# A change to a kernel

A Trainium2 kernel in raw Bass. Each change is traced through the code before it is run; then its result is given, and at the end why.

## The inputs

From the reference program:

~~~python
D_MODEL = 1024
BATCH = 1
SEQ = 512
DEPTH = 2
CHUNK = 64
N_META = 16
Q_BLOCK = 128
HEAD_DIM = 64
DIFF_WIDTH = D_MODEL // 2
FOX_WIDTH = D_MODEL - DIFF_WIDTH
DIFF_HEADS = DIFF_WIDTH // (2 * HEAD_DIM)
FOX_HEADS = FOX_WIDTH // HEAD_DIM
ROT_DIM = HEAD_DIM // 4
ROPE_THETA = 500000.0
RMS_EPS = 1e-6
SUBLN_EPS = 1e-5
COL_SIZES = (DIFF_WIDTH, DIFF_WIDTH, DIFF_WIDTH, DIFF_WIDTH,
             FOX_WIDTH, FOX_WIDTH, FOX_WIDTH, FOX_HEADS, FOX_WIDTH)
D_IN = 4 * DIFF_WIDTH + 4 * FOX_WIDTH + FOX_HEADS
DEPTH_2 = 1
MEM_LEN = 256
NSA_HEADS = 8
NSA_KV_HEADS = 2
NSA_GROUP = NSA_HEADS // NSA_KV_HEADS
SB_HEADS = 8
MIX_WIDTH = (NSA_HEADS + SB_HEADS) * HEAD_DIM
CMP_LEN = 32
CMP_STRIDE = 16
CMP_HIDDEN = 256
SEL_BLOCK = 64
SEL_TOPK = 16
WINDOW = 512
ROT_DIM_2 = HEAD_DIM // 4
MEM_HEADS = 4
D_FF = 2816
NORM_EPS = 1e-6
NEG = -1e30
FORCE_SCORE = 1e4
KV_W = NSA_KV_HEADS * HEAD_DIM
IN_COLS = sum(IN_SPLITS)
_drawn_inputs = setup_inputs
def setup_inputs(seed=0):
    out = dict(first_inputs(seed))
    for name, value in second_inputs(seed + 1).items():
        if name != "x":
            out[name + "_2"] = value
    return out
def setup_inputs(seed=0):
    import zlib
    import numpy as np
    out = dict(_drawn_inputs(seed))
    spreads = {}
    factors = {'forget_bias': 3.593,
     'subln_gain': 5.716,
     'nsa_q_norm_2': 8.0,
     'nsa_kc_norm_2': 8.0,
     'nsa_ks_norm_2': 8.0,
     'nsa_kw_norm_2': 8.0,
     'cmp_pos_k_2': 8.0,
     'cmp_pos_v_2': 3.254,
     'mem_x_norm_2': 8.0,
     'mem_kv_norm_2': 8.0,
     'mem_q_norm_2': 8.0,
     'mem_k_norm_2': 8.0,
     'ffn2_norm_2': 3.24}
    for name, (base, spread) in spreads.items():
        noise = np.random.default_rng([zlib.crc32(name.encode()), seed]).standard_normal(out[name].shape)
        drawn = base * np.exp(spread * noise) if base else spread * noise
        out[name] = __import__('jax').numpy.asarray(drawn.astype(out[name].dtype))
    for name, factor in factors.items():
        out[name] = (out[name] * factor).astype(out[name].dtype)
    return out
~~~

## The kernel

This version passes the check below. Parts that the changes do not touch are left out, as marked.

~~~python
import math
from contextlib import ExitStack
import numpy as np
import concourse.bass as bass
from concourse import mybir
F32 = mybir.dt.float32
F32R = mybir.dt.float32r
I32 = mybir.dt.int32
ALU = mybir.AluOpType
ACT = mybir.ActivationFunctionType
AX = mybir.AxisListType
D = 1024
T = 512
M = 16
L = M + T
# ... lines 16 to 53 left out
CHUNKS = chunk_list()
CHUNK = {key: i for i, (key, _, _) in enumerate(CHUNKS)}
# ... lines 56 to 82 left out
class Signal:
    counting = True
    def __init__(self, sem):
        self.sem, self.n, self.at = sem, 0, Values()
    def __call__(self, *key):
# ... lines 88 to 92 left out
        return self.sem, 1
    def __getitem__(self, key):
        return self.sem, self.at[key if isinstance(key, tuple) else (key,)]
    def now(self):
        return self.sem, self.n
# ... lines 98 to 103 left out
class Waits:
    def __init__(self, e):
        self.e, self.seen = e, {}
    def wait_ge(self, sem, value):
        if value > self.seen.get(sem, 0):
            self.e.wait_ge(sem, value)
            self.seen[sem] = value
def program(nc, wstream, xT, memT, pos, const, param, out):
    offs = [0]
    for _, n, _ in CHUNKS:
        offs.append(offs[-1] + 128 * n)
    ctx = ExitStack()
    with ctx:
        def sem(name):
            return ctx.enter_context(nc.semaphore(name))
        def signal(name):
# ... lines 120 to 138 stand in the diff
        swap.close()
        xh = sb("xh", [128, KT, L], F32R)
        xl = sb("xl", [128, KT, L], F32R)
        raw = [sb(f"raw{i}", [128, CW]) for i in range(2)]
        wh = [sb(f"wh{i}", [128, CW], F32R) for i in range(2)]
        wl = [sb(f"wl{i}", [128, CW], F32R) for i in range(2)]
        cst = sb("cst", [128, NC1 - NC0])
        xm = sb("xm", [128, KT, 48], F32R)
        identR = sb("identR", [128, 128], F32R)
        maskR = sb("maskR", [128, 200], F32R)
# ... lines 149 to 154 stand in the diff
        rst = sb("rst", [128, L])
        tmpn = sb("tmpn", [128, 2, L])
        nm = sb("nm", [128, 8])
        rs = sb("rs", [128, 4, 8])
        rr = sb("rr", [128, 2, 8])
        osb, fin = tmpn, xb
        PS = ctx.enter_context(nc.psum_tensor("ps", [128, 8 * 512], F32))
        one = ExitStack()
        swap = ExitStack()
        xh1, xl1 = (sb(n, [128, KT, L], F32R, at=swap) for n in ("xh1", "xl1"))
        swap.close()
# ... lines 166 to 181 left out
        cos2, sin2 = cs[:, 0, :], cs[:, 1, :]
# ... lines 183 to 231 left out
        def C(name, a=None, b=None):
            lo, hi = CONST[name]
            t, base = (cst2, NC1) if lo >= NC1 else (cst, NC0)
            return t[:, lo - base:hi - base] if a is None else t[:, lo - base + a:lo - base + b]
# ... lines 236 to 245 left out
        def claim(on, b, n, *until):
            for k in range(b, b + n):
                for s in freed[k]:
                    on.wait_ge(*s)
                freed[k] = until
            return PS[:, 512 * b:512 * (b + n)]
        def split_cols(ap, halves, m):
            return ap.rearrange("p (a b) -> p a b", a=halves)[:, :, 0:m]
        def three(ap, halves):
            return ap.rearrange("p (a b) -> p a b", a=halves)
        slot_user = {}
        for i, (key, _, whole) in enumerate(CHUNKS):
            slot_user[i] = (whole, key)
        def load_weights(e, on, first, last):
            for c in range(first, last):
                if c >= 2:
                    was_split, was = slot_user[c - 2]
                    if was_split:
                        on.wait_ge(*w_hi[PART[was]])
                        on.wait_ge(*w_lo[PART[was]])
                    else:
                        on.wait_ge(*tile[was])
                n = CHUNKS[c][1]
                src = wstream[offs[c]:offs[c + 1]].rearrange("(p n) -> p n", p=128)
                e.dma_start(raw[c % 2][:, 0:n], src).then_inc(d_raw[c % 2], 16)
        def split_hi(e, on, p):
# ... lines 272 to 278 left out
            e.activation(wh[p % 2][:, 0:n], raw[c % 2][:, 0:n], ACT.Copy).then_inc(*w_hi(p))
        def split_lo(e, on, p):
# ... lines 281 to 284 left out
            on.wait_ge(*w_hi[p])
# ... lines 286 to 291 left out
        def early_tile(e, on, key, o, n, x_hi_of, x_lo_of, src, between=None):
# ... lines 293 to 296 left out
            on.wait_ge(*w_hi[p])
# ... lines 298 to 308 left out
        def feature_tile(e, on, key, o, n, c0, x, src=None, nk=KT, col=None, last=True):
# ... lines 310 to 312 left out
            halves = 2 if n > 512 else 1
            m = n // halves
            on.wait_ge(*w_hi[p])
# ... lines 316 to 327 left out
        def part_of_tile(e, on, key, o, half, lo, hi, x, c0, src):
# ... lines 329 to 331 left out
            on.wait_ge(*w_hi[p])
# ... lines 333 to 342 left out
        def norm_pe(e, on, st, n, halves, k0, a0, extra=None):
# ... lines 344 to 347 left out
            for j, (slot, s) in enumerate(a0):
                on.wait_ge(*s)
                for i in range(halves):
                    e.matmul(o[:, i, :], C("mean"), scratch[:, slot, i * m:i * m + m], start=j == 0,
                             stop=j == len(a0) - 1).then_inc(*sums(st, j, i))
        def norm_act_scale(e, on, st, n, halves, k0, last, r):
            o = split_cols(PS[:, 512 * k0:512 * (k0 + halves)], halves, n // halves)
            on.wait_ge(*sums[st, last, halves - 1])
            e.activation(three(r, halves), o, ACT.Ln, bias=1e-6).then_inc(*a_one(st, "ln"))
            on.wait_ge(*a_one[st, "ln"])
            e.activation(r, r, ACT.Exp, scale=-0.5).then_inc(*a_one(st, "scale"))
        def gained_hi(e, on, st, k, src, gain, dh, *ready):
            for s in ready:
                on.wait_ge(*s)
            e.activation(dh, src, ACT.Copy, scale=gain).then_inc(*x_hi(st, k))
        def gained_lo(e, on, st, k, src, gain, dh, dl):
            on.wait_ge(*x_hi[st, k])
            e.scalar_tensor_tensor(dl, src, gain, dh.bitcast(F32), ALU.mult, ALU.subtract).then_inc(*v_lo(st, k))
        def turned_scale_pe(e, on, st, firsts, r, of=(0, 2, 4, 6)):
# ... lines 367 to 370 left out
            m.then_inc(*one_mm("rt", st))
        def turned_scale_dve(e, on, st, n, dst):
            on.wait_ge(*one_mm["rt", st])
# ... lines 374 to 376 left out
        bank, turns = {}, {}
        def pair(key, of=(0, 2, 4, 6)):
            turns[of] = turns.get(of, -1) + 1
            bank[key] = of[turns[of] % len(of)]
            return bank[key]
        def next_pair(b, of=(0, 2, 4, 6)):
            turns[of] = of.index(b) - 1
        def out_of(key, n):
            halves = 2 if n > 512 else 1
            b = bank[key]
            return split_cols(PS[:, 512 * b:512 * (b + halves)], halves, n // halves)
        def summed_at(st):
            return 3 if st == "mix" else 2
        def square(e, on, st, k, src, ready, free):
# ... lines 391 to 393 left out
            e.activation(scratch[:, k % 2 if k else summed_at(st), 0:n], src, ACT.Square).then_inc(*sq(st, k))
        def slot_free(st, k, first):
            return first[k] if k < 3 else [acc[st, k - 2]]
        def add_square(e, on, st, k, n):
            if 0 < k < KT - 1:
                on.wait_ge(*sq[st, k])
# ... lines 400 to 402 left out
                e.tensor_tensor(total, total, scratch[:, k % 2, 0:n], ALU.add).then_inc(*acc(st, k))
        SUMMED = lambda st: [(summed_at(st), acc[st, KT - 2]), (1, sq[st, KT - 1])]
        def shape(l, kind):
# ... lines 406 to 427 stand in the diff
            on.wait_ge(*v_out[key])
# ... lines 429 to 437 stand in the diff
            else:
                on.wait_ge(*p_one["clear", l, 0])
                for j in range(2):
                    e.tensor_tensor(QA[64 * j:64 * j + 64, 2 * c + j, c0:c0 + n], u[64 * j:64 * j + 64],
                                    v[64 * j:64 * j + 64], ALU.add).then_inc(*roped(*key, "add", j))
# ... lines 443 to 451 left out
        def token_pe(e, on, v, l, ncols, x, firsts, until, src=None, of=tuple(range(8))):
            th, tl = src or (xh, xl)
            outs = []
            for half in range(2):
                p = PART[v, l, half]
                hh, ll = wh[p % 2], wl[p % 2]
                on.wait_ge(*w_hi[p])
                on.wait_ge(*w_lo[p])
                for i, a in enumerate(firsts):
                    if half == 0:
                        outs.append(claim(on, pair((v, l, i), of), 1, *until(i))[:, 0:ncols])
                    if i == 0 and v in META_VALUES:
                        on.wait_ge(*v_one["meta rows", l])
# ... lines 465 to 479 left out
                    if i == len(firsts) - 1:
                        r.then_inc(*tile(v, l, half))
                    elif half:
                        r.then_inc(*rows(v, l, i))
# ... lines 484 to 489 left out
        def proj_pe(e, on, l):
            st = "n%d" % l
            for j, (kind, c) in enumerate(FEATS):
                key = (kind, l, c)
                n, c0 = shape(l, kind)
                claim(on, pair(key), 2, v_out[key])
                if l == 0 and j < 2:
                    early_tile(e, on, key, out_of(key, n), n, lambda k: x_hi[st, k], lambda k: v_lo[st, k], X[l],
                               (lambda: norm_pe(e, on, st, L, 2, pair(st), SUMMED(st))) if j else None)
                else:
                    feature_tile(e, on, key, out_of(key, n), n, c0, normed(st), X[l])
                if l and j == 0:
                    norm_pe(e, on, st, L, 2, pair(st), SUMMED(st))
                if j == 2:
# ... lines 504 to 512 stand in the diff
                    pass
            for _ in token_pe(e, on, "vb1", l, 264, normed(st), starts, lambda i: (v_out["vb1", l, i],), X[l]):
                pass
            next_pair(0)
            for c in range(8):
                key = ("gate", l, c)
                n, c0 = shape(l, "gate")
                claim(on, pair(key), 2, v_out[key])
                feature_tile(e, on, key, out_of(key, n), n, c0, normed(st), X[l])
                if c == 0:
# ... lines 523 to 528 left out
                    r.then_inc(*one_mm("forget", l))
        def lambda_pe(e, on):
            for l in range(2):
                ps = claim(on, pair(("lam", l)), 2, a_one["lam", l])
                on.wait_ge(*v_one["lam", l, 1])
                e.matmul(ps[:, 0:2], C("mean"), small[:, 8 * l:8 * l + 2], start=True, stop=True).then_inc(
# ... lines 535 to 546 left out
        def last_values_dve(e, on, l):
            for i in (0, 2, 4):
                n = 128 if i else 16
                on.wait_ge(*p_one["clear"])
# ... lines 551 to 554 left out
        def proj_act(e, on, l):
# ... lines 556 to 560 left out
            for j, (kind, c) in enumerate(FEATS):
                if l == 0 and j == 10:
                    for q in range(2):
                        b = 8 * q
                        on.wait_ge(*one_mm["lam", q])
# ... lines 566 to 569 left out
            for c in range(2):
                v = "va%d" % c
                split_hi(e, on, PART[v, l, 0] + 2)
                for i in (1, 3):
                    on.wait_ge(*token_done(v, l, i, 5))
                    on.wait_ge(*v_one["rt", st])
                    e.activation(VA[:, i, 256 * c:256 * c + 256], token_out(v, l, i, 256), ACT.Copy,
                                 scale=rT[:, i:i + 1]).then_inc(*a_out(v, l, i))
# ... lines 578 to 585 left out
            for c in range(8):
# ... lines 587 to 590 left out
                e.activation(G[:, c, c0:c0 + n], G[:, c, c0:c0 + n], ACT.Silu).then_inc(*a_out(*key))
# ... lines 592 to 595 left out
        def proj_dve(e, on, l):
# ... lines 597 to 599 left out
            for j, (kind, c) in enumerate(FEATS):
                key = (kind, l, c)
                n, c0 = shape(l, kind)
                halves = 2 if n > 512 else 1
                o, r = out_of(key, n), three(rst[:, c0:c0 + n], halves)
                on.wait_ge(*tile[key])
                if kind[0] == "d":
                    i = 4 * (kind == "dk") + c
# ... lines 608 to 614 stand in the diff
                                           ALU.mult, ALU.mult).then_inc(*v_out(*key))
                elif kind == "fq":
                    on.wait_ge(*p_one["clear", l, 1])
                    for q in (0, 64):
                        w = e.scalar_tensor_tensor(three(QB[q:q + 64, 2 * c + q // 64, c0:c0 + n], halves),
                                                   o[q:q + 64, :, :], 0.125, r[q:q + 64, :, :], ALU.mult, ALU.mult)
                    w.then_inc(*v_out(*key))
                else:
                    e.tensor_tensor(three(KB[:, c, :], 2), o, r, ALU.mult).then_inc(*v_out(*key))
                if j and FEATS[j - 1][0][0] == "d":
                    rope_dve(e, on, (FEATS[j - 1][0], l, FEATS[j - 1][1]))
                if j == 3:
                    turned_scale_dve(e, on, st, 5, rT)
                    on.wait_ge(*x_hi[st, KT - 1])
                    on.wait_ge(*v_lo[st, KT - 1])
                    on.wait_ge(*p_one["meta rows"])
                    e.tensor_copy(xm[:, :, 0:16], X[l][0][:, :, 0:16].bitcast(F32))
                    e.tensor_copy(xm[:, :, 32:48], X[l][1][:, :, 0:16].bitcast(F32)).then_inc(*v_one("meta rows", l))
            if l == 0:
                lambda_dve(e, on)
            for c in range(2):
                v = "va%d" % c
                for i in (0, 2, 4):
                    n = 16 if i == 0 else 128
                    on.wait_ge(*p_one["clear"])
# ... lines 640 to 643 left out
            for i in range(5):
# ... lines 645 to 647 left out
                on.wait_ge(*p_one["clear"])
# ... lines 649 to 658 left out
            def gate(c):
                key = ("gate", l, c)
                n, c0 = shape(l, "gate")
                halves = 2 if n > 512 else 1
# ... lines 663 to 667 left out
            on.wait_ge(*one_mm["forget", l])
# ... lines 669 to 676 left out
        def lambda_products(e, on):
            on.wait_ge(d_par, 16)
            on.wait_ge(*v_one["clear"])
# ... lines 680 to 696 left out
        def proj_pool(e, on, l):
            st = "n%d" % l
            if l:
                on.wait_ge(*tile["wout", 0, 7])
                for q, Q in enumerate(Q_of[l]):
                    e.memset(Q[:, :, :], 0.0).then_inc(*p_one("clear", l, q))
# ... lines 703 to 726 left out
        class Plan:
# ... lines 728 to 777 left out
            def slot_read(self, u):
                was = u - 4 * len(self.sets)
# ... lines 780 to 785 left out
            def bank(self, u):
# ... lines 787 to 951 left out
        def head_shape(key):
            kind, l, i = key
            nq = 16 if i < 0 else 128
# ... lines 955 to 967 left out
        def end_pe(e, on, plan, key, k):
# ... lines 969 to 975 left out
            elif (key[0], k) in (("diff", 4), ("fox", 1), ("mem", 1), ("nsa1", 4)):
                ntile = 2 if key[0] == "mem" else 4
                nq = head_shape(key)[3] if key[0] in ("diff", "fox") else 128
                f, _ = place(key)
# ... lines 980 to 985 left out
        def end_act(e, on, plan, key, k):
# ... lines 987 to 993 left out
            elif key[0] == "diff" and k == 0:
                _, _, i, nq, _ = head_shape(key)
# ... lines 996 to 1002 left out
            elif key[0] == "diff" and k == 2:
                _, _, i, nq, _ = head_shape(key)
# ... lines 1005 to 1009 left out
            elif (key[0], k) in (("diff", 5), ("fox", 2), ("mem", 2), ("nsa1", 5)):
                ntile = 2 if key[0] == "mem" else 4
                nq = head_shape(key)[3] if key[0] in ("diff", "fox") else 128
                dh, _, c0 = ends_in(key)
                t0 = 4 if key[0] == "fox" else 0
                f, _ = place(key)
# ... lines 1016 to 1019 left out
        def end_dve(e, on, plan, key, k):
# ... lines 1021 to 1035 left out
            if kind == "diff":
                _, l, i, nq, c0 = head_shape(key)
# ... lines 1038 to 1067 left out
            if kind in ("fox", "mem"):
                heads, ntile, hd = (8, 4, 64) if kind == "fox" else (4, 2, 64)
                nq, c0 = head_shape(key)[3:] if kind == "fox" else (128, M + 128 * key[1])
# ... lines 1071 to 1105 left out
        def end_low(e, on, key, signal_):
            ntile = 2 if key[0] == "mem" else 4
            nq = head_shape(key)[3] if key[0] in ("diff", "fox") else 128
            dh, dl, c0 = ends_in(key)
            t0 = 4 if key[0] == "fox" else 0
            f, _ = place(key)
# ... lines 1112 to 1115 left out
        def meta_pe(e, on, key, k):
            _, kind, l = key
# ... lines 1118 to 1148 left out
        def meta_dve(e, on, key, k):
            _, kind, l = key
# ... lines 1151 to 1153 left out
            def was():
# ... lines 1155 to 1186 left out
        def layer_plan(l):
# ... lines 1188 to 1199 left out
            for kind, i, m in [(kind, i, m + q) for kind, i, m in pairs for q in range(2)]:
# ... lines 1201 to 1204 left out
                was = [(v_end, (kind, l, i - 2, "recip" if fox else "q0"))] if i >= 2 else []
                mask = causalR if fox else chunkR
                first = min(n, 400)
# ... lines 1208 to 1220 left out
                units.append(Unit(
# ... lines 1222 to 1228 left out
                    first=m == (0 if fox else 1), last=m == 7, out_bank=out_at[key]))
# ... lines 1230 to 1236 left out
        def residual_pe(e, on, name, x, n, c0, put, src=None):
# ... lines 1238 to 1267 left out
        def wout_act(e, on, l):
            n, c0 = shape(l, "out")
            st = "n1" if l == 0 else "fin"
            for c in range(KT):
                split_hi(e, on, PART["wout", l, c] + 2)
                src = h[:, c, c0:c0 + n]
                dh, _, gain = next_of(l, c)
# ... lines 1275 to 1281 left out
        def wout_dve(e, on, l):
            n, c0 = shape(l, "out")
            st = "n1" if l == 0 else "fin"
            for c in range(KT):
                key = ("wout", l, c)
                halves = 2 if n > 512 else 1
# ... lines 1288 to 1293 left out
                if l and c:
# ... lines 1295 to 1297 left out
                    e.tensor_tensor(scratch[:, 3, 0:T], scratch[:, 3, 0:T], xb[:, c % 2, 0:T], ALU.add).then_inc(
# ... lines 1299 to 1303 left out
        def final_pe(e, on):
# ... lines 1305 to 1307 left out
            e.matmul(ps, C("mean"), scratch[:, 3, 0:T], start=True, stop=True).then_inc(*one_mm("gain"))
# ... lines 1309 to 1314 left out
        def final_dve(e, on):
            r = rst[:, 0:T]
            on.wait_ge(*one_mm["gain"])
            on.wait_ge(*a_one["fin", "scale"])
            e.tensor_tensor(r2, PS[:, 512 * bank["gain"]:512 * bank["gain"] + T], r, ALU.mult).then_inc(*v_one("r2", 0))
# ... lines 1320 to 1323 left out
        def ffn_pe(e, on, st):
# ... lines 1325 to 1335 left out
            for m in range(KT):
                ps = claim(on, pair((st, "d", m)), 1, v_out[st, "half", m])
                for q, (f0, nf) in enumerate(((0, 8), (8, 8), (16, 6))):
                    p = PART[st + "d", m, q]
                    hh, ll = wh[p % 2], wl[p % 2]
                    on.wait_ge(*w_hi[p])
                    on.wait_ge(*w_lo[p])
                    for kk in range(nf):
                        f = f0 + kk
                        on.wait_ge(*x_hi[st, "act", f])
# ... lines 1346 to 1349 left out
        def ffn_act(e, on, st):
# ... lines 1351 to 1358 left out
            for f in range(FT):
# ... lines 1360 to 1362 left out
                e.activation(xb[:, f % 2, 0:T], xb[:, f % 2, 0:T], ACT.Silu).then_inc(*a_out(st, "silu", f))
# ... lines 1364 to 1366 left out
                e.activation(aH[:, f, :], tmpn[:, f % 2, 0:T], ACT.Copy).then_inc(*x_hi(st, "act", f))
# ... lines 1368 to 1377 left out
        def ffn_dve(e, on, st):
# ... lines 1379 to 1381 left out
            for f in range(FT):
                b = bank[st, f]
                on.wait_ge(*tile[st + "g", f])
                e.tensor_tensor(xb[:, f % 2, 0:T], PS[:, 512 * b:512 * b + 512], r, ALU.mult).then_inc(
                    *v_out(st, "gate", f))
                on.wait_ge(*a_out[st, "silu", f])
                on.wait_ge(*tile[st + "u", f])
                if f >= 2:
                    on.wait_ge(*x_hi[st, "act", f - 2])
# ... lines 1391 to 1393 left out
                if st == "ffn1" and f < KT:
                    on.wait_ge(*sq["gain", f])
# ... lines 1396 to 1398 left out
            for m in range(KT):
                b = bank[st, "d", m]
                half = xb[:, m % 2, 0:T]
                on.wait_ge(*tile[st + "d", m, 2])
                e.scalar_tensor_tensor(half, PS[:, 512 * b:512 * b + 512], 0.5, r, ALU.mult, ALU.mult).then_inc(
                    *v_out(st, "half", m))
                on.wait_ge(*v_out[st, "half", m])
                e.tensor_tensor(h[:, m, M:L], h[:, m, M:L], half, ALU.add).then_inc(*v_out(st, "d", m))
# ... lines 1407 to 1409 left out
        def ffn_pool(e, on, st):
            aH, aL = (aH1, aL1) if st == "ffn1" else (aH2, aL2)
            for f in range(FT):
                split_lo(e, on, PART[st + "g", f] + 2)
                split_lo(e, on, PART[st + "u", f] + 2)
                on.wait_ge(*x_hi[st, "act", f])
# ... lines 1416 to 1431 left out
        def rotary_dve(e, on):
            ang, kk_, mm_ = scratch[:, 0, 0:T], scratch[:, 1, 0:T], scratch[:, 3, 0:T]
# ... lines 1434 to 1440 left out
            then(e.tensor_scalar(ang, ang, C("freq"), None, ALU.mult, ALU.bypass))
            yield
            for unit in (4096.0, 1.0):
                then(e.tensor_scalar(kk_, ang, float(np.float32(1.0 / (TWO_PI * unit))), MAGIC, ALU.mult, ALU.add))
                then(e.tensor_scalar(kk_, kk_, -MAGIC, None, ALU.add, ALU.bypass))
                for v in pieces(TWO_PI * unit):
                    then(e.scalar_tensor_tensor(ang, kk_, -v, ang, ALU.mult, ALU.add))
                    yield
            e.tensor_scalar(ang, ang, math.pi, -math.pi, ALU.min, ALU.max).then_inc(*v_one("angles"))
            on.wait_ge(*v_one.now())
            then(e.scalar_tensor_tensor(mm_, ang, -1.0, ang, ALU.mult, ALU.max))
            e.tensor_scalar(mm_, mm_, -1.0, math.pi / 2, ALU.mult, ALU.add).then_inc(*v_one("shifted"))
            yield
        def rotary_act(e, on):
            on.wait_ge(*v_one["angles"])
            e.activation(sin2, scratch[:, 0, 0:T], ACT.Sin).then_inc(*a_one("sin"))
            on.wait_ge(*v_one["shifted"])
            e.activation(cos2, scratch[:, 3, 0:T], ACT.Sin).then_inc(*a_one("cos"))
# ... lines 1459 to 1464 stand in the diff
        def head_gain(key):
            return {"nq": gq8, "mq": gmq8, "mk": P_("g_mk")}.get(key[0]) if key[0] != "nk" else \
                P_("g_ks") if key[1] == 0 else P_("g_kw")
        def xb_read(on, key):
            if key == ("mq", 1):
                on.wait_ge(*v_out["mk", 1, "put"])
# ... lines 1471 to 1477 stand in the diff
                return 256, xb[:, 0, 256 * c:256 * c + 256], scratch[:, 3, 256 * c:256 * c + 256]
            if kind == "mq":
                return T, xb[:, 1 - c, 0:T], scratch[:, c, 0:T]
            return T, xb[:, NORMED.index(key) % 2, 0:T], scratch[:, 3, 0:T]
        def head_out_dve(e, on, key, r):
            n, x_, _ = head_cols(key)
            on.wait_ge(*tile[key])
            xb_read(on, key)
            e.tensor_tensor(x_, PS[:, 512 * bank[key]:512 * bank[key] + n], r, ALU.mult).then_inc(*v_out(*key))
        def head_square_act(e, on, key, free):
            n, x_, s = head_cols(key)
# ... lines 1489 to 1491 left out
            e.activation(s, x_, ACT.Square).then_inc(*sq(*key))
        def head_norm_pe(e, on, key, of):
            n, _, s = head_cols(key)
            ps = claim(on, pair(("norm",) + key, of), 1, a_one[("mean",) + key])
            on.wait_ge(*sq[key])
            e.matmul(ps[:, 0:n], C("blk"), s, start=True, stop=True).then_inc(*sums(*key))
        def head_norm_act(e, on, key):
            n, _, s = head_cols(key)
            b = bank[("norm",) + key]
            on.wait_ge(*sums[key])
            e.activation(s, PS[:, 512 * b:512 * b + n], ACT.Ln, bias=1e-6).then_inc(*a_one("mean", *key))
            on.wait_ge(*a_one.now())
            e.activation(s, s, ACT.Exp, scale=-0.5).then_inc(*a_one("scale", *key))
        def head_norm_dve(e, on, key):
            n, x_, s = head_cols(key)
# ... lines 1507 to 1517 stand in the diff
                c = key[1]
                if key[0] == "nq":
                    found.append((a, b, [QN[a:b, 2 * c + g, :]], [QN[a_:b_, 2 * c + g, :]]))
# ... lines 1521 to 1524 left out
        def head_rope_dve(e, on, key):
            n, x_, _ = head_cols(key)
            u, v = scratch[:, 0, 0:n], scratch[:, 1, 0:n]
            i = NORMED.index(key)
            if i:
                on.wait_ge(*a_out[NORMED[i - 1] + ("high", 1)])
                on.wait_ge(*roped[NORMED[i - 1] + ("low",)])
            on.wait_ge(*x_norm[key])
# ... lines 1533 to 1541 stand in the diff
            u = scratch[:, 0, 0:head_cols(key)[0]]
            for g, (p0, p1, highs, lows) in enumerate(highs_lows(key)):
                on.wait_ge(*a_out[key + ("high", g)])
                on.wait_ge(*roped[key + ("add",)])
                for j, dst in enumerate(lows):
                    r = e.tensor_tensor(dst, u[p0:p1, :], highs[0].bitcast(F32), ALU.subtract)
            r.then_inc(*roped(*key, "low"))
        def head_rope_act(e, on, key):
            n, _, _ = head_cols(key)
            on.wait_ge(*roped[key + ("add",)])
            for g, (p0, p1, highs, lows) in enumerate(highs_lows(key)):
                for dst in highs:
                    r = e.activation(dst, scratch[p0:p1, 0, 0:n], ACT.Copy)
# ... lines 1555 to 1561 stand in the diff
        def hooks_dve(e, on, j, between=None):
            for what, key in hooks(j):
                if what == "norm":
                    head_norm_dve(e, on, key)
# ... lines 1566 to 1597 left out
        def mix_act(e, on):
# ... lines 1599 to 1612 left out
            def gates_out(v, i):
                ps = token_out("nv", v, i, 264)
                on.wait_ge(*token_done("nv", v, i, 4))
                if v:
                    on.wait_ge(*v_out["nv", v, i])
# ... lines 1618 to 1634 left out
            e.activation(strictR, C("strictT"), ACT.Copy).then_inc(*a_one("strict"))
            for c in range(4):
                split_hi(e, on, PART["ks", c] + 2)
        def mix_dve(e, on):
# ... lines 1639 to 1645 left out
            for s in range(2):
# ... lines 1647 to 1655 left out
                on.wait_ge(*p_one["y"])
# ... lines 1657 to 1686 left out
            def values_out(v, i):
                src = token_out("nv", v, i, 256).rearrange("p (a b d) -> p a b d", a=2, b=2)
                on.wait_ge(*token_done("nv", v, i, 4))
                on.wait_ge(*v_one["zeros"])
                e.tensor_scalar(VSB[:, i, 2 * (v - 1):2 * (v - 1) + 2, 0:4:3, :], src, rT[:, i:i + 1], None,
                                ALU.mult, ALU.bypass).then_inc(*v_out("nv", v, i))
# ... lines 1693 to 1707 left out
            on.wait_ge(*a_out["nv", 2, 3])
# ... lines 1709 to 1715 left out
        def mix_pool(e, on):
            on.wait_ge(*tile["ffn1d", 7, 2])
            e.memset(Y[0][:, :, 64:66, :], 0.0)
            e.memset(Y[1][:, :, 64:66, :], 0.0).then_inc(*p_one("y"))
# ... lines 1720 to 1734 left out
        x_ = kcx[:, 0:64]
# ... lines 1736 to 1846 left out
        def compressed_dve(e, on, i, k):
            S3 = three(PS[:, 512 * ONE_BANK:512 * ONE_BANK + 256], 8)
            P3, mx = three(scratch[:, 0, 0:256], 8), small[:, 32:40]
            def was():
# ... lines 1851 to 1875 left out
        def nsa_end_dve(e, on, plan, key, k):
# ... lines 1877 to 1879 left out
            def was():
# ... lines 1881 to 2008 left out
                    e.tensor_scalar(sp, o, 0.0, None, ALU.max, ALU.bypass).then_inc(*v_out("sb", "max", a, j))
# ... lines 2010 to 2019 left out
                    e.tensor_tensor(sp, sp, Ab[:, u, j, 0:n], ALU.add).then_inc(*v_out("sb", "sp", a, j))
# ... lines 2021 to 2029 left out
                        e.tensor_copy(RT[:, u, 384:512], sp).then_inc(*v_out("sb", "rt", a, 3))
# ... lines 2031 to 2036 left out
        def sb_pool(e, on):
            for t_ in range(4):
                f, _ = place(("sb", t_))
# ... lines 2040 to 2131 left out
        def memory_dve(e, on):
            on.wait_ge(*pv["sb", 7])
            e.memset(QM[:, :, :], 0.0).then_inc(*v_one("qm"))
            for c in range(KT):
                key = ("wout2", c)
                on.wait_ge(*tile[key])
                e.tensor_tensor(h[:, c, M:L], h[:, c, M:L], PS[:, 512 * bank[key]:512 * bank[key] + T], ALU.add).then_inc(
# ... lines 2139 to 2141 left out
                for k in (2 * c - 2, 2 * c - 1) if 1 <= c < 5 else ():
                    gained_lo(e, on, "memkv", k, hm[:, k, :], P_("g_memkv", k, k + 1), mh[:, k, :], ml[:, k, :])
                    if k:
                        on.wait_ge(*sq["mem", k])
# ... lines 2146 to 2154 left out
            for c in range(2):
                head_norm_dve(e, on, ("mk", c))
                on.wait_ge(*x_norm["mk", c])
                e.tensor_copy(KM[:, c, :], head_cols(("mk", c))[1]).then_inc(*v_out("mk", c, "put"))
            head_out_dve(e, on, ("mq", 1), rst[:, 0:T])
            for c in range(2):
# ... lines 2161 to 2163 left out
                on.wait_ge(*x_norm["mq", c])
# ... lines 2165 to 2168 left out
                r.then_inc(*v_out("mq", c, "put"))
# ... lines 2170 to 2224 left out
        def scalar(e, on):
# ... lines 2226 to 2235 left out
            e.activation(maskR[:, :], xb[:, 0, 128:328], ACT.Copy).then_inc(*a_one("ident"))
# ... lines 2237 to 2246 left out
        def vector(e, on):
# ... lines 2248 to 2250 left out
            e.memset(small[:, 0:64], 0.0).then_inc(*v_one("clear"))
            on.wait_ge(d_gain, 16)
            on.wait_ge(*v_one["clear"])
# ... lines 2254 to 2267 left out
            sb_dve(e, on)
            memory_dve(e, on)
            ffn_dve(e, on, "ffn2")
        def gpsimd(e, on):
# ... lines 2272 to 2277 stand in the diff
            split_lo(e, on, 3)
            e.memset(NCh[:, :].bitcast(F32), 0.0)
            e.memset(LF[:, :, :], 0.0).then_inc(*p_one("clear"))
            for l in range(2):
                proj_pool(e, on, l)
                attention_pool(e, on, plans[l])
                parts_pool(e, on, ("wout", l, 0), ("wout", l, 7))
            ffn_pool(e, on, "ffn1")
            mix_pool(e, on)
            attention_pool(e, on, plans["nsa"])
# ... lines 2288 to 2293 stand in the diff
            load_weights(e, on, 0, 1)
            for i in range(1, 4):
                e.dma_start(h[:, 2 * i:2 * i + 2, :], xT[:, 2 * i:2 * i + 2, :]).then_inc(d_x[i], 16)
            load_weights(e, on, 1, 2)
# ... lines 2298 to 2310 stand in the diff
            load_weights(e, on, CHUNK["wout2", 2], len(CHUNKS))
            for m in range(KT):
                on.wait_ge(*v_out["ffn2", "d", m])
                e.dma_start(out[:, m, :], h[:, m, M:L]).then_inc(d_out, 16)
# ... lines 2315 to 2330 left out
        def _(e):
            tensor(e, Waits(e))
        @block.scalar
        def _(e):
            scalar(e, Waits(e))
        @block.vector
        def _(e):
            vector(e, Waits(e))
        @block.gpsimd
        def _(e):
            gpsimd(e, Waits(e))
        @block.sync
        def _(e):
            sync(e, Waits(e))
def constants():
    c = np.zeros((128, NCONST), np.float32)
    def put(name, v):
        c[:, CONST[name][0]:CONST[name][1]] = v
    i = np.arange(128)
    put("ident", np.eye(128))
    put("mean", 1.0 / D)
    put("blk", (i[:, None] // 64 == i[None, :] // 64) / 64.0)
# ... lines 2353 to 2359 stand in the diff
    put("strictT", np.where(i[:, None] >= i[None, :], NEG, 0.0))
    put("chunk", np.where((i[None, 64:] >= 64) & (i[:, None] < 64), NEG, 0.0))
    put("pick", (i[:, None] == np.arange(8)) | (i[:, None] == 32 + np.arange(8)))
    put("tri", np.where(i[:, None] >= i[None, :], -1.0, 0.0))
    put("negone", -1.0)
    n = np.arange(32)
    q = i[:, None, None] + 128 * np.arange(4)[None, :, None]
    seen = (16 * n[None, None, :] + 31 <= q) & (n[None, None, :] < 31)
    put("cmpadd", np.where(seen, 0.0, NEG).reshape(128, 128))
    put("cmp01", np.where(seen, 1.0, 0.0).reshape(128, 128))
# ... lines 2370 to 2380 stand in the diff
def by_cols(w, width=128):
    r = rows(w)
    return [r[:, :, a:a + width].reshape(-1) for a in range(0, w.shape[1], width)]
def by_halves(w):
    r = rows(w)
    return [r[:, 0:4].reshape(-1), r[:, 4:8].reshape(-1)]
def pieces_of(w, sizes):
    at, out = 0, []
# ... lines 2389 to 2392 left out
def weights(a):
    out = []
    for l in range(2):
        dq, dk, dv, dg, fq, fk, fv, ff, fg = pieces_of(a["w_in"][l], (512,) * 7 + (8, 512))
# ... lines 2397 to 2422 left out
    for pair in zip(by_cols(q.reshape(D, 8, 64)[:, heads].reshape(D, 512)), by_cols(qs)):
# ... lines 2424 to 2428 left out
    for pair in zip(seq, w1):
# ... lines 2430 to 2459 left out
    return np.concatenate([parts[n] for n in PARAM], axis=1)
def kernel(**inputs):
    import concourse.bacc as bacc
    from concourse.bass_utils import run_bass_kernel_spmd as run
    a = {k: np.asarray(v) for k, v in inputs.items()}
    hT = np.concatenate([a["meta_tokens"], a["x"][0]], axis=0).T
    arrays = {
        "wstream": weights(a),
        "xT": rows(hT),
        "memT": rows(a["mem_2"][0].T),
        "pos": a["positions_2"].reshape(T),
        "const": constants(),
# ... lines 2472 to 2478 stand in the diff
    r = run(nc, [arrays], core_ids=[0])
    got = r.results[0]["out"]
    return got.transpose(2, 1, 0).reshape(1, T, D)
~~~

## The check

Each version is built for the chip and then run in the instruction-level simulator with its race detector on. The run must end, and the outputs must be finite and agree with the reference within bounds. A version can fail by a data race, a semaphore race, a deadlock, NaN or inf, wrong values, a read of memory that it has not written, or a refusal by the build. The simulator fills memory that was never written with NaN and refuses most reads of bytes that still belong to an earlier tile.

## Change 1, to the kernel above

~~~diff
--- before.py
+++ after.py
@@ -120,19 +120,20 @@
             return Signal(sem("s_" + name))
         def sb(name, shape, dt=F32, at=None):
             return (at or ctx).enter_context(nc.sbuf_tensor(name, shape, dt))
-        tile, rows, sums, rot = signal("tile"), signal("rows"), signal("sums"), signal("rot")
+        tile, rows, sums = signal("tile"), signal("rows"), signal("sums")
         score, flip, pv, turn, one_mm = signal("score"), signal("flip"), signal("pv"), signal("turn"), signal("one_mm")
         w_hi, x_hi, sq, a_out = signal("w_hi"), signal("x_hi"), signal("sq"), signal("a_out")
         prob, a_flip, a_end, a_one = signal("prob"), signal("a_flip"), signal("a_end"), signal("a_one")
         acc, x_norm, v_lo, v_out, roped = signal("acc"), signal("x_norm"), signal("v_lo"), signal("v_out"), signal("roped")
         peak, v_flip, mixed, v_end, v_one = signal("peak"), signal("v_flip"), signal("mixed"), signal("v_end"), signal("v_one")
         w_lo, x_lo, p_meta, p_one = signal("w_lo"), signal("x_lo"), signal("p_meta"), signal("p_one")
-        every = [tile, rows, sums, rot, score, flip, pv, turn, one_mm, w_hi, x_hi, sq, a_out, prob, a_flip, a_end,
+        every = [tile, rows, sums, score, flip, pv, turn, one_mm, w_hi, x_hi, sq, a_out, prob, a_flip, a_end,
                  a_one, acc, x_norm, v_lo, v_out, roped, peak, v_flip, mixed, v_end, v_one, w_lo, x_lo, p_meta, p_one]
         d_raw = [sem("d_raw0"), sem("d_raw1")]
         d_gain, d_mats, d_cst, d_par, d_pos, d_cst2, d_mem, d_out = (
             sem(n) for n in ("d_gain", "d_mats", "d_cst", "d_par", "d_pos", "d_cst2", "d_mem", "d_out"))
         d_x = [sem(f"d_x{i}") for i in range(4)]
+        d_swap = [sem("d_swap0"), sem("d_swap1")]
         h = sb("h", [128, KT, L])
         swap = ExitStack()
         QA1, QB1 = (sb(n, [128, 8, L], at=swap) for n in ("QA1", "QB1"))
@@ -149,6 +150,7 @@
         ident = identR[:, :].bitcast(F32)
         causalR, chunkR, pickR = maskR[:, 0:128], maskR[:, 128:192], maskR[:, 192:200]
         xb = sb("xb", [128, 2, L])
+        xs = sb("xs", [128, 2, L])
         par = sb("par", [128, NPARAM])
         small = sb("small", [128, 256])
         scratch = sb("scratch", [128, 4, L])
@@ -406,22 +408,27 @@
             return (L, 0) if l == 0 or kind in ("dk", "fk") else (T, M)
         starts = [0] + [M + 128 * i for i in range(4)]
         FEATS = [(kind, c) for q in ("q", "k") for c in range(4) for kind in ("d" + q, "f" + q)]
-        def rope_pe(e, on, key):
-            kind, l, c = key
-            n, _ = shape(l, kind)
-            i = 4 * (kind == "dk") + c
-            b = pair(("rope",) + key)
-            claim(on, b, 2, roped[key + ("sin",)])
-            o = out_of(("rope",) + key, n)
-            m = o.shape[2]
-            on.wait_ge(*v_out[key])
-            for j in range(o.shape[1]):
-                r = e.matmul(o[:, j, :], C("rot"), xb[:, i % 2, j * m:j * m + m], start=True, stop=True)
-            r.then_inc(*rot(*key))
+        def swap_source(key):
+            kind, c = key[0], key[-1]
+            if kind[0] == "d":
+                return 4 * (kind == "dk") + c + 8 * key[1], shape(key[1], kind)[0], v_out[key]
+            return 16 + NORMED.index(key), T, x_norm[key]
+        def swapped(key):
+            i = swap_source(key)[0]
+            return d_swap[i % 2], 64 * (i // 2 + 1)
+        def swap_rows(e, on, key):
+            i, n, made = swap_source(key)
+            on.wait_ge(*made)
+            if i >= 2:
+                on.wait_ge(*roped[SWAPS[i - 2] + ("sin",)])
+            else:
+                on.wait_ge(*p_one["swap clear"])
+            for b in (0, 64):
+                for to, of in ((b, b + 8), (b + 8, b)):
+                    e.dma_start(xs[to:to + 8, i % 2, 0:n], xb[of:of + 8, i % 2, 0:n]).then_inc(d_swap[i % 2], 16)
         def rope_dve(e, on, key):
             kind, l, c = key
             n, c0 = shape(l, kind)
-            halves = 2 if n > 512 else 1
             i = 4 * (kind == "dk") + c
             x_, u, v = xb[:, i % 2, 0:n], scratch[:, 0, 0:n], scratch[:, 1, 0:n]
             QA = Q_of[l][0]
@@ -429,9 +436,8 @@
             on.wait_ge(*sums["n%d" % l, 1, 1])
             on.wait_ge(*roped.now())
             e.tensor_tensor(u, x_, C("cos", c0, c0 + n), ALU.mult).then_inc(*roped(*key, "cos"))
-            on.wait_ge(*rot[key])
-            e.tensor_tensor(three(v, halves), out_of(("rope",) + key, n), three(C("sin", c0, c0 + n), halves),
-                            ALU.mult).then_inc(*roped(*key, "sin"))
+            on.wait_ge(*swapped(key))
+            e.tensor_tensor(v, xs[:, i % 2, 0:n], C("sin", c0, c0 + n), ALU.mult).then_inc(*roped(*key, "sin"))
             on.wait_ge(*roped.now())
             if kind == "dk":
                 e.tensor_tensor(KA[:, c, :], u, v, ALU.add).then_inc(*roped(*key, "add", 1))
@@ -504,9 +510,7 @@
                     turned_scale_pe(e, on, st, starts, rst)
                 if l == 0 and j == 9:
                     lambda_pe(e, on)
-                if j and FEATS[j - 1][0][0] == "d":
-                    rope_pe(e, on, (FEATS[j - 1][0], l, FEATS[j - 1][1]))
-            next_pair((bank["rope", "dk", l, 3] + 2) % 8, of=tuple(range(8)))
+            next_pair((bank["fk", l, 3] + 2) % 8, of=tuple(range(8)))
             for v in ("va0", "va1"):
                 for _ in token_pe(e, on, v, l, 256, normed(st), starts,
                                   lambda i: ((a_out if i % 2 else v_out)[v, l, i],), X[l]):
@@ -608,7 +612,7 @@
                     if i >= 2:
                         was = ("dk", l, c - 2) if kind == "dk" and c >= 2 else ("dq", l, i - 2)
                         on.wait_ge(*roped[was + ("cos",)])
-                        on.wait_ge(*rot[was])
+                        on.wait_ge(*swapped(was))
                     else:
                         on.wait_ge(*a_one["ident"])
                     e.scalar_tensor_tensor(three(xb[:, i % 2, 0:n], halves), o, 0.125 if kind == "dq" else 1.0, r,
@@ -1459,6 +1463,7 @@
         SINGLES, TOKENS, HOOKED, HELD = (0, 1, 2, 3, 4, 5), (0, 1, 2, 3, 4), (5,), 6
         MIX = [("nq", 0), ("qs", 0), ("nq", 1), ("qs", 1), ("nq", 2), ("qs", 2), ("nq", 3), ("qs", 3), ("nk", 0), ("nk", 1)]
         NORMED = [x for x in MIX if x[0][0] == "n"]
+        SWAPS = [(kind, l, c) for l in range(2) for kind in ("dq", "dk") for c in range(4)] + NORMED
         def hooks(j):
             found = [("rope", MIX[j - 3])] if 3 <= j < 13 and MIX[j - 3] in NORMED else []
             return found + ([("norm", MIX[j - 1])] if 1 <= j < 11 and MIX[j - 1] in NORMED else [])
@@ -1471,7 +1476,7 @@
             elif key in NORMED[2:]:
                 was = NORMED[NORMED.index(key) - 2]
                 on.wait_ge(*roped[was + ("cos",)])
-                on.wait_ge(*rot[was])
+                on.wait_ge(*swapped(was))
         def head_cols(key):
             kind, c = key
             if kind == "mk":
@@ -1507,11 +1512,6 @@
             on.wait_ge(*a_one[("scale",) + key])
             on.wait_ge(*v_one["lam"])
             e.scalar_tensor_tensor(x_, x_, head_gain(key), s, ALU.mult, ALU.mult).then_inc(*x_norm(*key))
-        def head_rope_pe(e, on, key, of):
-            n, x_, _ = head_cols(key)
-            ps = claim(on, pair(("rope",) + key, of), 1, roped[key + ("sin",)])
-            on.wait_ge(*x_norm[key])
-            e.matmul(ps[:, 0:n], C("rot"), x_, start=True, stop=True).then_inc(*rot(*key))
         def highs_lows(key):
             found = []
             for g, (a, b), (a_, b_) in zip((0, 1), ((0, 64), (64, 128)), ((64, 128), (0, 64))):
@@ -1533,9 +1533,8 @@
             on.wait_ge(*a_one["cos"])
             on.wait_ge(*sums["mix", 1, 0])
             e.tensor_tensor(u, x_, cos2, ALU.mult).then_inc(*roped(*key, "cos"))
-            on.wait_ge(*rot[key])
-            b = bank[("rope",) + key]
-            e.tensor_tensor(v, PS[:, 512 * b:512 * b + n], sin2, ALU.mult).then_inc(*roped(*key, "sin"))
+            on.wait_ge(*swapped(key))
+            e.tensor_tensor(v, xs[:, i % 2, 0:n], sin2, ALU.mult).then_inc(*roped(*key, "sin"))
             on.wait_ge(*roped.now())
             e.tensor_tensor(u, u, v, ALU.add).then_inc(*roped(*key, "add"))
         def head_low_dve(e, on, key):
@@ -1555,7 +1554,8 @@
                 r.then_inc(*a_out(*key, "high", g))
         def hooks_pe(e, on, j):
             for what, key in hooks(j):
-                (head_norm_pe if what == "norm" else head_rope_pe)(e, on, key, SINGLES if j < 10 else HOOKED)
+                if what == "norm":
+                    head_norm_pe(e, on, key, SINGLES if j < 10 else HOOKED)
         def hooks_act(e, on, j):
             for what, key in hooks(j):
                 (head_norm_act if what == "norm" else head_rope_act)(e, on, key)
@@ -2272,6 +2272,7 @@
             e.memset(xm[:, :, :].bitcast(F32), 0.0).then_inc(*p_one("meta rows"))
             split_lo(e, on, 0)
             split_lo(e, on, 1)
+            e.memset(xs[:, :, :], 0.0).then_inc(*p_one("swap clear"))
             e.memset(QB[:, :, :], 0.0).then_inc(*p_one("clear", 0, 1))
             e.memset(QA[:, :, :], 0.0).then_inc(*p_one("clear", 0, 0))
             split_lo(e, on, 2)
@@ -2288,6 +2289,23 @@
             sb_pool(e, on)
             memory_pool(e, on)
             ffn_pool(e, on, "ffn2")
+        def load_layer(e, on, l, first):
+            for j in range(len(FEATS)):
+                stop = CHUNK["dq", l, 0] + j + 4
+                load_weights(e, on, first, stop)
+                first = stop
+                if FEATS[j][0][0] == "d":
+                    swap_rows(e, on, (FEATS[j][0], l, FEATS[j][1]))
+            return first
+        def load_mix(e, on):
+            order_ = [CHUNK[key] for key in MIX] + [CHUNK["nv", v, half] for v in range(3) for half in range(2)]
+            at = CHUNK["nq", 1]
+            for key in NORMED:
+                stop = order_[MIX.index(key) + 5]
+                load_weights(e, on, at, stop)
+                swap_rows(e, on, key)
+                at = stop
+            load_weights(e, on, at, CHUNK["wout2", 2])
         def sync(e, on):
             e.dma_start(par[:, 0:64], param[:, 0:64]).then_inc(d_gain, 16)
             e.dma_start(h[:, 0:2, :], xT[:, 0:2, :]).then_inc(d_x[0], 16)
@@ -2298,13 +2316,15 @@
             e.dma_start(cst[:, :], const[:, NC0:NC1]).then_inc(d_cst, 16)
             e.dma_start(xb[:, 0, 0:NC0], const[:, 0:NC0]).then_inc(d_mats, 16)
             e.dma_start(par[:, 64:NPARAM], param[:, 64:NPARAM]).then_inc(d_par, 16)
-            load_weights(e, on, 2, CHUNK["ffn1g", 2])
+            at = load_layer(e, on, 0, 2)
+            at = load_layer(e, on, 1, at)
+            load_weights(e, on, at, CHUNK["ffn1g", 2])
             on.wait_ge(*one_mm["gain"])
             e.dma_start(posi, pos.partition_broadcast(128)).then_inc(d_pos, 16)
             load_weights(e, on, CHUNK["ffn1g", 2], CHUNK["nq", 1])
             on.wait_ge(*tile["ffn1d", 7, 2])
             e.dma_start(cst2[:, :], const[:, NC1:NCONST]).then_inc(d_cst2, 16)
-            load_weights(e, on, CHUNK["nq", 1], CHUNK["wout2", 2])
+            load_mix(e, on)
             on.wait_ge(*pv["sb", 7])
             on.wait_ge(*a_out["sb", "out", 3])
             e.dma_start(hm[:, :, :], memT).then_inc(d_mem, 16)
@@ -2353,7 +2373,7 @@
     rot = np.zeros((128, 128))
     for b in (0, 64):
         for d in range(8):
-            rot[b + d + 8, b + d] = -1.0
+            rot[b + d + 8, b + d] = 1.0
             rot[b + d, b + d + 8] = 1.0
     put("rot", rot)
     put("causal", np.where(i[None, :] > i[:, None], NEG, 0.0))
@@ -2370,11 +2390,12 @@
     d = i % 64
     theta = np.float32(500000.0)
     f8 = theta ** (-np.arange(0, 16, 2, dtype=np.float32) / np.float32(16))
-    put("freq", np.where(d < 16, f8[d % 8], 0.0)[:, None])
+    side = np.where(d < 8, np.float32(-1), np.float32(1))
+    put("freq", np.where(d < 16, side * f8[d % 8], 0.0)[:, None])
     inv = (np.float32(1.0) / (theta ** (np.arange(0, 16, 2, dtype=np.float32) / np.float32(16)))).astype(np.float32)
     ang = np.where(d < 16, inv[d % 8], 0.0).astype(np.float32)[:, None] * np.arange(L, dtype=np.float32)[None, :]
     put("cos", np.cos(ang.astype(np.float64)))
-    put("sin", np.sin(ang.astype(np.float64)))
+    put("sin", side[:, None] * np.sin(ang.astype(np.float64)))
     return c
 def rows(w):
     return w.reshape(w.shape[0] // 128, 128, w.shape[1]).transpose(1, 0, 2)
@@ -2472,7 +2493,7 @@
         "param": params(a),
     }
     arrays = {k: np.ascontiguousarray(v) for k, v in arrays.items()}
-    nc = bacc.Bacc("TRN2", target_bir_lowering=False, num_devices=1)
+    nc = bacc.Bacc("TRN2", target_bir_lowering=False, num_devices=1, dynamic_dma_scratch_size=1024)
     args = [nc.dram_tensor(k, v.shape, mybir.dt.from_np(v.dtype), kind="ExternalInput").ap() for k, v in arrays.items()]
     args.append(nc.dram_tensor("out", (128, KT, T), F32, kind="ExternalOutput").ap())
     program(nc, *args)
~~~

### Trace

1. Hunks in order.
 - Signal `rot` goes; `d_swap0` and `d_swap1` arrive.
 - SBUF `xs` [128, 2, 528] F32 is new.
 - `rope_pe` becomes `swap_source`, `swapped` and `swap_rows`, which issue DMAs `xb` -> `xs`. `rope_dve` multiplies `xs` by sin instead of reading PSUM.
 - `proj_pe` drops the rope claims, and `next_pair` starts from `bank["fk", l, 3]`.
 - `proj_dve` and `xb_read` wait on `swapped(was)`.
 - `SWAPS` is added. `head_rope_pe` goes, `head_rope_dve` reads `xs`, and `hooks_pe` skips ropes.
 - Pool gains the `xs` memset.
 - Sync gains `load_layer` and `load_mix`.
 - `rot`, `freq` and `sin` constants change sign.
 - The DMA scratch becomes 1024.

2. Is the rotation the same? Formerly `rot[b+d+8, b+d] = -1.0` gave output row b+d = -x[b+d+8], and row b+d+8 = x[b+d]. Now the pairs (b, b+8) and (b+8, b) put x[b+8..b+15] in rows b..b+7, and the reverse. `side` is -1 for d < 8, so the sin product carries the minus. The cosine table uses the unsigned angle. For the second model `freq` is signed, so `ang` is negative there. Range reduction subtracts a rounded multiple for either sign. `mm_` is max(-ang, ang), so the cosine argument is pi/2 - |ang|, unchanged. The values agree.

3. What do rows 16..63 of each half of `xs` contain? The DMAs never write them. Pool does: `e.memset(xs[:, :, :], 0.0).then_inc(*p_one("swap clear"))`. Their sin is zero, and finite zero times zero is zero. Sync waits for this signal at i = 0 and 1 before any DMA writes `xs`. Vector reads after the DMA counts, whose issue followed that wait, so the memset is ordered too. The memset precedes `split_lo(2)` on Pool and follows splits 0 and 1, whose weights sync has already loaded.

4. Semaphore arithmetic. Four DMAs of +16 make 64 per key. Layer 0 has i = 0..7, layer 1 has 8..15, and `NORMED` has 16..21. i = 0 waits d_swap0 >= 64; i = 2 waits 128; i = 15 waits d_swap1 >= 512; i = 21 waits 64*11 = 704, and eleven odd keys supply exactly that. `FEATS` order yields dq0..3 then dk0..3, matching `SWAPS`.

5. Can increments of i meet the wait for i-2? The Trainium skill's page "DMA: Bandwidth & Descriptors" warns that two DMAs in flight on one semaphore can satisfy a lower threshold early. The four here are awaited only at their combined total, so no partial count is used. The next group waits `roped[SWAPS[i - 2] + ("sin",)]`, and Vector signals that only after waiting `swapped` for i-2. The groups therefore never overlap. Eight partitions may use fewer than 16 engines, yet the full increment still means all data landed.

6. Buffer reuse. The RAW on `xb` is closed by `on.wait_ge(*made)`, with `v_out[key]` or `x_norm[key]`. WAR on `xb`: at dq2, Vector waits `swapped(("dq", l, 0))` before its write; at dk0, `was` is dq2, again the same slot. In the mix, nq2 waits `swapped(("nq", 0))`. Layer 1's first two keys have only the old ident wait, but Vector consumed `swapped` for 6 and 7 in layer 0's ropes. WAR on `xs` is the sin signal. For NORMED, x_ slot is `NORMED.index(key) % 2`, and 16+index has that parity.

7. Shapes: layer 1 dq has n = 512 and c0 = 16; `xb`, `xs`, `u` and `v` all span 0:n while sin spans c0:c0+n. dk uses 528. The two SBUF inputs of the sin product start at partition 0.

8. Does sync now block a weight that Vector needs? Layer 0, j = 0: stop = 4, so chunks 2 and 3 load, awaiting splits 0 and 1. Then swap 0 awaits `v_out[dq0]`, which needs tile 0 and the norm matmul inside feature 1; both weights are present. Middle, j = 8 (dk0): chunks through 11 are loaded, needing split 9, hence tile 7. Its swap needs `v_out` of feature 8 and sin of dq2, executed at Vector step 5. Last swap, j = 14: chunks through 17 are loaded, needing split 15 and so tile 13. Vector's rope of feature 14 is at step 15, whose weight is present. Layer 1 has the same offsets. The `cst`, `d_mats` and parameter DMAs precede `load_layer`.

9. Same question in the mix. nq0: stop is MIX index 5, so 2, 3 and 4 load, then sync awaits `x_norm[nq0]`, made at hook 1. Its rope is hook 3, needing tile 3 and `w1` 3 at most. nq2: 7 and 8 load, and norm is hook 5. nk0: nv0 half 1 and nv1 half 0 load before its wait at hook 9. nk1: nv1 half 1 loads, awaiting split of nv0 half 1, whose slot frees at tile nk1; the norm of nk1 is hook 10 and its rope hook 12. Its sin wait names nq3, rope hook 9. No cycle appears. The full weight-list lines are left out; the printed pairs fit this order.

10. PSUM after removal: `claim` awaits `freed[k]` for each bank, so the changed rotation remains guarded. `bank["fk", l, 3]` is even, and +2 modulo 8 is 0, 2, 4 or 6, a valid member of the eight-bank tuple. `head_norm_pe` still claims SINGLES or HOOKED. Waits removed with `rope_pe` protected its own `xb` read and bank only. Any leftover `C("rot")` user would pair +1 with the signed sine consistently.

11. Space: `xs` costs 2*528*4 = 4224 bytes per partition. The scratch setting is 1024; the skill puts the default carveout at 16 KiB, so 15360 bytes return and net use falls. That carveout serves descriptors of DMAs issued from Pool, and every printed DMA is on sync. The Trainium skill does not say whether the builder bounds this size.

12. Weighing: the riskiest new access is the DMA write of `xs` slot i%2 over data Vector read two keys earlier. It is closed by `on.wait_ge(*roped[SWAPS[i - 2] + ("sin",)])`. The blocking sync queue traced without a cycle, and no certain fault emerged. Unprinted chunk order and the scratch size leave a modest risk; the forecast is a pass.

Verdict before the run: it passes the check (chance of passing: 80 in 100).

### Result

The version passed the check. It also gave the right result on a Trainium2 chip.

## Why change 1 passed

A near version deadlocked:

~~~text
DeadlockException: Deadlock detected!
simulate(): machine quiescent with 17 timeline(s) still parked — deadlock:
  core 0 I-11441: parked on SemWait { wait: SyncWait { sync_type: semaphore, id: 130, ant_name: Some("d_raw0"), wait_mode: sem_ge_imm, wait_value: Some(32), wait_reg: None }, receive_overhead_ns: 4 }
  core 0 I-14126: parked on SemWait { wait: SyncWait { sync_type: semaphore, id: 115, ant_name: Some("s_a_one"), wait_mode: sem_ge_imm, wait_value: Some(3), wait_reg: None }, receive_overhead_ns: 11 }
[cut]
~~~

From that version to this one:

~~~diff
--- before.py
+++ after.py
@@ -2291,9 +2291,11 @@
             ffn_pool(e, on, "ffn2")
         def load_layer(e, on, l, first):
-            at = CHUNK["dq", l, 0]
             for j in range(len(FEATS)):
-                load_weights(e, on, max(first, at + j + 3), at + j + 4)
+                stop = CHUNK["dq", l, 0] + j + 4
+                load_weights(e, on, first, stop)
+                first = stop
                 if FEATS[j][0][0] == "d":
                     swap_rows(e, on, (FEATS[j][0], l, FEATS[j][1]))
+            return first
         def load_mix(e, on):
             order_ = [CHUNK[key] for key in MIX] + [CHUNK["nv", v, half] for v in range(3) for half in range(2)]
@@ -2315,8 +2317,7 @@
             e.dma_start(xb[:, 0, 0:NC0], const[:, 0:NC0]).then_inc(d_mats, 16)
             e.dma_start(par[:, 64:NPARAM], param[:, 64:NPARAM]).then_inc(d_par, 16)
-            load_layer(e, on, 0, 2)
-            load_weights(e, on, CHUNK["dq", 0, 0] + len(FEATS) + 3, CHUNK["dq", 1, 0] + 3)
-            load_layer(e, on, 1, 0)
-            load_weights(e, on, CHUNK["dq", 1, 0] + len(FEATS) + 3, CHUNK["ffn1g", 2])
+            at = load_layer(e, on, 0, 2)
+            at = load_layer(e, on, 1, at)
+            load_weights(e, on, at, CHUNK["ffn1g", 2])
             on.wait_ge(*one_mm["gain"])
             e.dma_start(posi, pos.partition_broadcast(128)).then_inc(d_pos, 16)
~~~

The risk is sync's one in-order queue: it carries the weight chunks and the swaps, so a swap that waits on Vector can hold back a weight that Vector's input needs. What keeps it right is `load_weights(e, on, first, stop)` with `first = stop` and `return first`. Every chunk is issued once, in order, and each layer 0 swap follows the chunks that its source needs.

In the near version `load_layer(e, on, 0, 2)` computed `max(first, at + j + 3)`. With `at` taken as 0 (the list is unprinted), the first trip is `max(2, 3)` to 4: only chunk 3, so chunk 2 is never issued. `d_raw0` stands at 16 after chunk 0, while the split of chunk 2 needs 32. That matches the instruction parked on `d_raw0` with `wait_value: Some(32)`. Chunk 4 cannot supply the increment, because its load waits for chunk 2's split. Sync is likely stopped even sooner, in the first swap, on `v_out`. The wait for 3 on `s_a_one` is likely downstream.

The rule comes from the code: each raw chunk must be issued before the split that counts on it. The data side is held by `on.wait_ge(*made)`, `on.wait_ge(*roped[SWAPS[i - 2] + ("sin",)])` and `on.wait_ge(*swapped(key))`.

The trace in hindsight. The forecast was right. Step 8 decided it: it listed chunks 2 and 3 for the first trip, then followed the middle and last trips, and step 9 did the same for the mix. Recounted, 64, 128, 512 and 704 hold, as do 4224 and 15360 bytes. Steps 8 and 9 rest on the unprinted order of `CHUNKS`, which step 9 says. The pass settles for the simulator and the build the doubts over that order and over `dynamic_dma_scratch_size=1024`. The separate chip run gave the right result.

To carry over. When waiting DMAs are interleaved with a weight stream on one issuing queue, check that the load ranges join with no missing chunk, above all on the first trip. Then check that each wait needs only chunks already issued.
